# A change to a kernel

A Trainium2 kernel in raw Bass. Each change is traced through the code before it is run; then its result is given, and at the end why.

## The inputs

From the reference program:

~~~python
D_MODEL = 1024
BATCH = 1
SEQ = 512
DEPTH = 2
DEC_BATCH = 8
DEC_SEQ = 4
PAST_LEN = 2048
PAGE_SIZE = 128
HEAD_DIM = 64
EPS = 1e-6
ROPE_THETA = 10000.0
NEG_INF = -1e30
BIG = 1e9
FOX_HEADS = 8
FOX_WIDTH = FOX_HEADS * HEAD_DIM
FOX_QBLOCK = 128
FOX_GATE_BIAS = 4.0
POOL_WINDOWS = (2, 4, 8, 16)
POOL_GROUPS = len(POOL_WINDOWS)
POOL_WIDTH = D_MODEL - FOX_WIDTH
POOL_GROUP_CH = POOL_WIDTH // POOL_GROUPS
POOL_BUF = max(POOL_WINDOWS) - 1
AB_IN = 3 * FOX_WIDTH + FOX_HEADS + POOL_WIDTH
NSA_HEADS = D_MODEL // HEAD_DIM
NSA_KV_HEADS = 4
NSA_KV_WIDTH = NSA_KV_HEADS * HEAD_DIM
NSA_BRANCHES = 3
NSA_IN = NSA_HEADS * HEAD_DIM + 6 * NSA_KV_WIDTH + NSA_BRANCHES * NSA_HEADS
CMP_BLOCK = 32
CMP_STRIDE = 16
CMP_HIDDEN = 256
SEL_BLOCK = 64
SEL_TOPK = 16
WINDOW = 512
NSA_QBLOCK = 32
D_FF = ((8 * D_MODEL + 3 * 256 - 1) // (3 * 256)) * 256
N_AB = (DEPTH + 1) // 2
N_NSA = DEPTH // 2
kernel_name = 'fox_pool_nsa_adaln_decoder_step'
~~~

The reference program's inputs, by name, type and shape:

~~~text
x_prompt: float32 [1, 512, 1024]
x_sample: float32 [8, 4, 1024]
cache_fox_k: float32 [1, 160, 128, 8, 64]
cache_fox_v: float32 [1, 160, 128, 8, 64]
cache_fox_logf: float32 [1, 160, 128, 8]
state_pool: float32 [1, 8, 15, 512]
cache_nsa_kc: float32 [1, 160, 128, 4, 64]
cache_nsa_vc: float32 [1, 160, 128, 4, 64]
cache_nsa_ks: float32 [1, 160, 128, 4, 64]
cache_nsa_vs: float32 [1, 160, 128, 4, 64]
state_nsa_kw: float32 [1, 8, 512, 4, 64]
state_nsa_vw: float32 [1, 8, 512, 4, 64]
page_table: int32 [8, 16]
c_prompt: float32 [1, 1024]
c_sample: float32 [8, 1024]
w_mod: float32 [2, 1024, 6144]
b_mod: float32 [2, 6144]
norm_mix: float32 [2, 1024]
norm_ffn: float32 [2, 1024]
w_up: float32 [2, 1024, 5632]
w_down: float32 [2, 2816, 1024]
ab_w_in: float32 [1, 1024, 2056]
ab_b_fgate: float32 [1, 8]
ab_q_norm: float32 [1, 64]
ab_k_norm: float32 [1, 64]
ab_pool_map: float32 [1, 4, 128, 128]
ab_pool_scale: float32 [1, 512]
ab_w_out: float32 [1, 1024, 1024]
nsa_w_in: float32 [1, 1024, 2608]
nsa_b_gate: float32 [1, 48]
nsa_q_norm: float32 [1, 64]
nsa_k_norm: float32 [1, 3, 64]
nsa_cmp_pos_k: float32 [1, 32, 64]
nsa_cmp_w1_k: float32 [1, 2048, 256]
nsa_cmp_w2_k: float32 [1, 256, 64]
nsa_cmp_pos_v: float32 [1, 32, 64]
nsa_cmp_w1_v: float32 [1, 2048, 256]
nsa_cmp_w2_v: float32 [1, 256, 64]
nsa_w_out: float32 [1, 1024, 1024]
~~~

## The kernel

This version passes the check below. Parts that the changes do not touch are left out, as marked.

~~~python
from contextlib import ExitStack, contextmanager
import numpy as np
import concourse.bass as bass
from concourse import mybir
F32 = mybir.dt.float32
I32 = mybir.dt.int32
U32 = mybir.dt.uint32
F32R = mybir.dt.float32r
ALU = mybir.AluOpType
ACT = mybir.ActivationFunctionType
AX = mybir.AxisListType
ds = bass.ds
P = 128
D = 1024
KD = D // P
TP = 512
NB = 8
TS = 4
NS = NB * TS
NT = TP + NS
HALF = NT // 2
PT_TILES = TP // P
PAST = 2048
PAGE = 128
HD = 64
# ... lines 26 to 29 left out
FH = 8
DFF = 2816
KF = DFF // P
NSA_BR = 3
STRIDE = 16
CPP = PAGE // STRIDE
RUN = 16
NCMP = PAST // STRIDE - 1
NCMP_P = TP // STRIDE - 1
NSEL = PAST // 64 + 1
POOLW = (2, 4, 8, 16)
SCALE = HD ** -0.5
GELU_C = 0.7978845608028654
SLOT = 4096
# ... lines 44 to 50 stand in the diff
def take(engine, semaphore, value=1):
    engine.wait_ge(semaphore, value)
    engine.sem_clear(semaphore)
class Chain:
# ... lines 55 to 60 left out
class Kernel:
# ... lines 62 to 67 left out
    def stage(self):
# ... lines 69 to 73 left out
        with ExitStack() as held:
            def sb(name, shape, dt=F32):
                return held.enter_context(nc.sbuf_tensor(f"{name}_{number}", shape, dt))
            def sem(name):
                made.append(semaphores.enter_context(nc.semaphore(f"{name}_{number}")))
                return made[-1]
# ... lines 80 to 97 left out
    def keep(self, name, shape, dt=F32):
        return self.top.enter_context(self.nc.sbuf_tensor(name, shape, dt))
    def setup(self, early_sem):
        nc, i = self.nc, self.i
        self.ps = self.top.enter_context(nc.psum_tensor("ps", [P, 8, 512], F32))
        ps = self.ps
        self.CN = self.keep("CN", [P, CONST])
        off = [0]
        def part(n):
            off[0] += n
            return self.CN[:, off[0] - n:off[0]]
        self.ident, self.bd, self.rot, self.after, self.dmask = (part(P) for _ in range(5))
# ... lines 110 to 112 left out
        self.ones = part(P)
        self.cmask = part(PT_TILES * NCMP_P).rearrange("p (i c) -> p i c", i=PT_TILES)
        self.cvalid = part(1)
        self.overlap = part(NSEL)
        self.sel8 = part(NS)
        self.pmod = part(1)
        self.VT = self.keep("VT", [P, P])
        self.CT = self.keep("CT", [P, 82])
        self.X = self.keep("X", [P, KD, NT])
        self.H = self.keep("H", [P, KD, NT])
        self.mod = self.keep("mod", [P, 2, 48, 9])
        self.ids = self.keep("ids", [P, 3, NB], U32)
        self.CV = self.keep("CV", [P, KD, 32])
# ... lines 126 to 132 stand in the diff
        with self.stage() as (sb, sem):
# ... lines 134 to 200 stand in the diff
                    self.mod_turn(pe, work, 0)
# ... lines 202 to 229 stand in the diff
            if pad:
                held.enter_context(self.nc.sbuf_tensor(name + "_pad", [P, pad // 4], F32))
            return held.enter_context(self.nc.sbuf_tensor(name, shape, F32))
    def mod_work(self, name, sem, MR, W, rounds, banks):
        d = dict(rounds=rounds, banks=banks, slots=W.shape[1], W=W, MR=MR)
        d["full"] = [sem(f"{name}_full{n}") for n in range(d["slots"])]
        return d | {x: sem(f"{name}_{x}") for x in ("used", "rows", "turned", "added")}
    def mod_load(self, engine, d, n):
        (l, r), k, s = d["rounds"][n // KD], n % KD, n % d["slots"]
        if n >= d["slots"]:
            engine.wait_ge(d["used"], n - d["slots"] + 1)
        engine.dma_start(d["W"][:, s, :], self.i["w_mod"][l, k * P:(k + 1) * P, r * 2048:(r + 1) * 2048]).then_inc(d["full"][s], 16)
    def mod_bite(self, pe, d, n):
        i, k, s = n // KD, n % KD, n % d["slots"]
        pe.wait_ge(d["full"][s], 16 * (n // d["slots"] + 1))
# ... lines 245 to 248 left out
    def mod_rows(self, act, d, i):
# ... lines 250 to 252 left out
        self.nc.scalar.copy(d["MR"], self.ps[:, d["banks"][i][0], :]).then_inc(d["rows"], 1)
    def mod_turn(self, pe, d, i):
        pe.wait_ge(d["rows"], i + 1)
# ... lines 256 to 266 left out
    def norm_tiles(self, sb, sem, l, which, spare, root=None):
        mod = self.mod
        if root is None:
            S, V, R = spare + [sb(x, [P, NT])[:, :] for x in ("S", "V", "R")[len(spare):]]
        else:
            S, V, R = None, None, root
# ... lines 273 to 277 left out
    SQUARES, SUM = 6, 7
    def square(self, act, n, k):
        if k >= 2:
            act.wait_ge(n["added"], k - 1)
        self.nc.scalar.activation(self.H[:, self.SQUARES if k else self.SUM, :], self.X[:, k, :], ACT.Square).then_inc(n["sq"], 1)
    def add_square(self, dve, link, n, k):
        dve.wait_ge(n["sq"], k + 1)
        link(self.nc.vector.tensor_tensor(self.H[:, self.SUM, :], self.H[:, self.SUM, :], self.H[:, self.SQUARES, :], ALU.add))
        dve.sem_inc(n["added"], 1)
    def root_act(self, act, n):
        nc, s = self.nc, n["sem"]
# ... lines 289 to 295 left out
        last.then_inc(n["sem"]["ms"], 1)
    def root_dve(self, dve, link, n, meanwhile):
        s, V = n["sem"], n["V"]
        dve.wait_ge(s["ms"], 1)
        link(self.nc.vector.tensor_scalar(V.rearrange("p (h n) -> p h n", h=2), self.ps[:, 0:2, 0:HALF], 1.0 / D, EPS, ALU.mult, ALU.add))
        dve.sem_inc(s["v"], 1)
        meanwhile()
        dve.wait_ge(s["r"], 1)
        newton(self.nc, link, n["R"], V, n["S"])
    def norm_act(self, act, n, XH, keep, meal=None, between={}):
        nc, H, s = self.nc, self.H, n["sem"]
# ... lines 307 to 320 left out
    def norm_pe(self, pe, n, meal=None):
# ... lines 322 to 330 left out
    def norm_dve(self, dve, link, n, XH, XL, cut_first, meal=None):
        nc, ps, X, H, s = self.nc, self.ps, self.X, self.H, n["sem"]
# ... lines 333 to 336 left out
        link(nc.vector.tensor_tensor(A[:, :, :], A[:, :, :], n["gain"].unsqueeze(2).to_broadcast([P, KD, 9]), ALU.mult))
# ... lines 338 to 344 left out
        dve.sem_inc(s["decode"], 1)
# ... lines 346 to 349 left out
        for k in range(KD):
            nc.vector.scalar_tensor_tensor(H[:, k, 0:TP], X[:, k, 0:TP], A[:, k, 0:1], R[:, 0:TP], ALU.mult, ALU.mult).then_inc(s["h"], 1)
            if k == 0:
                dve.wait_ge(s["x_high"], 1)
                nc.vector.tensor_tensor(XL[:, :, TP:NT], H[:, :, TP:NT], XH[:, :, TP:NT].bitcast(F32), ALU.subtract).then_inc(s["x_cut"], 1)
# ... lines 355 to 360 left out
        link(self.nc.vector.tensor_copy(hi, values))
        return self.nc.vector.tensor_tensor(lo, values, hi.bitcast(F32), ALU.subtract)
    def product(self, banks, w_hi, w_lo, x_hi, x_lo, first, last):
        for w, x, start, stop in ((w_hi, x_hi, first, False), (w_hi, x_lo, False, False), (w_lo, x_hi, False, last)):
# ... lines 365 to 377 stand in the diff
            tmp = sb("tmp" + name, [P, NS])
            n_ = self.norm_tiles(sb, sem, *norm, [out[:, 2 * blocks - x, :] for x in (1, 2, 3)], root) if norm else None
            full = [sem(f"w_full{s}") for s in range(raw_slots)]
            free = [sem(f"w_free{s}") for s in range(raw_slots)]
            cut = [sem(f"w_cut{s}") for s in range(2)]
            used = [sem(f"w_used{s}") for s in range(2)]
            done = [sem(f"mm_done{m}") for m in range(2)]
            pfree = [sem(f"ps_free{m}") for m in range(2)]
            dc, x_high, x_cut, slices = sem("dc"), sem("x_high"), sem("x_cut"), sem("w_slices")
# ... lines 387 to 392 stand in the diff
                def _(sp):
                    def load(j, part):
# ... lines 395 to 403 stand in the diff
                        beside.load(sp)
                    if more and meal:
                        more(sp)
                    for j in range(1, blocks):
                        for part in range(2):
                            take(sp, free[part % raw_slots])
                            load(j, part)
                    if more and not meal:
                        more(sp)
                    if beside:
                        beside.store(sp)
                if beside:
# ... lines 416 to 422 left out
                            pe.wait_ge(n_["sem"]["x_cut"], k + 2)
# ... lines 424 to 466 left out
                def _(act):
                    for m in range(2):
                        act.sem_inc(pfree[m], 1)
# ... lines 470 to 473 left out
                    for j in range(blocks):
                        for m in range(2 if residual is None else 0):
                            take(act, done[m])
                            if m == 1:
                                act.sem_inc(used[1], 1)
                            nc.scalar.copy(out[:, 2 * j + m, :].rearrange("p (h n) -> p h n", h=2),
                                           ps[:, 2 * m:2 * m + 2, 0:HALF]).then_inc(pfree[m], 1)
                        for m in range(2 if squares else 0):
                            act.wait_ge(sums["new"], 2 * j + m + 1)
                            self.square(act, sums, 2 * j + m)
                        if beside:
                            beside.scalar(act, j)
                @block.vector
                def _(dve):
# ... lines 488 to 490 left out
                            dve.wait_ge(x_high, k + 1)
                            nc.vector.tensor_tensor(XL[:, k, :], x[:, k, :], XH[:, k, :].bitcast(F32), ALU.subtract).then_inc(x_cut, 1)
                    def cut_first():
# ... lines 494 to 499 stand in the diff
                            k = slice(ks[0], ks[-1] + 1)
                            link(self.split(link, WH[:, 0, k, :], WL[:, 0, k, :], raw[:, k, :]))
                            dve.sem_inc(slices, 1)
                            if into is not None:
# ... lines 504 to 512 stand in the diff
                        dve.sem_inc(free[s], 1)
                    def add_block(c):
                        X, l, g = self.X, *residual
                        for m in range(2):
                            take(dve, done[m])
                            if m == 1:
                                dve.sem_inc(used[1], 1)
                            chunk = 2 * c + m
                            if squares and chunk >= 2:
                                self.add_square(dve, link, sums, chunk - 1)
                            gate = self.mod[:, l, ds(chunk + g, 1), 0:1].rearrange("p a b -> p (a b)")
                            gate_s = self.mod[:, l, ds(chunk + g, 1), 1:9].rearrange("p a b -> p (a b)")
                            for a, b, bank in ((0, HALF, 0), (HALF, TP, 1)):
                                xc = X[:, ds(chunk, 1), a:b].rearrange("p a n -> p (a n)")
                                nc.vector.scalar_tensor_tensor(xc, ps[:, 2 * m + bank, 0:b - a], gate, xc, ALU.mult, ALU.add)
                            link(nc.vector.tensor_tensor(tmp[:, :].rearrange("p (b t) -> p b t", b=NB),
                                                         ps[:, 2 * m + 1, TP - HALF:HALF].rearrange("p (b t) -> p b t", b=NB),
                                                         gate_s.unsqueeze(2).to_broadcast([P, NB, TS]), ALU.mult))
                            xs = X[:, ds(chunk, 1), TP:NT].rearrange("p a n -> p (a n)")
                            link(nc.vector.tensor_tensor(xs, xs, tmp[:, :], ALU.add))
                            dve.sem_inc(pfree[m], 1)
# ... lines 534 to 540 stand in the diff
                            cut_weights(0)
                        if residual is not None:
                            add_block(c)
                        if beside:
                            beside.vector(dve, link, c)
                    dve.sem_inc(used[1], 1)
                    if norm:
# ... lines 548 to 550 left out
                    if not (norm or made) and into is None:
                        cut_x(range(K))
# ... lines 553 to 556 left out
    def swiglu(self, l, meal=None, more=None):
        nc, ps, H = self.nc, self.ps, self.H
        up = self.i["w_up"][l].rearrange("(k p) (u n) -> p u k n", p=P, u=2)
        down = self.i["w_down"][l]
        with self.stage() as (_, sem_a):
            DOWN = H[:, :, :].rearrange("p k n -> p (k n)")[:, 0:KF // 2 * 256].rearrange("p (k n) -> p k n", k=KF // 2)
            down_in = sem_a("down_in")
            with self.stage() as (sb, sem):
                G = sb("G", [P, KF, NT])
# ... lines 566 to 573 left out
                silu, used = sem("up_silu"), seven.used
# ... lines 575 to 590 left out
                            pe.wait_ge(n_["sem"]["x_cut"], k + 2)
# ... lines 592 to 652 left out
                        seven.sums_of_x(dve, link, n_["sem"]["kept"])
# ... lines 654 to 676 left out
    def finish(self):
        nc, ps, X = self.nc, self.ps, self.X
        with self.stage() as (sb, sem):
            Y = sb("Y", [P, 5, D])
            tr, ev, st = sem("tr"), sem("ev"), sem("y_stored")
# ... lines 682 to 712 left out
class Seven:
    A11, A12, S1, A22, S2, S4, S3 = range(7)
    PLACES = 4, 7, 5, 6
    def __init__(self, kernel, sem, name, WH, WL, S, E, XH, XL, TH, TL, slots):
        self.k, self.nc, self.ps = kernel, kernel.nc, kernel.ps
        self.WH, self.WL, self.S, self.E, self.XH, self.XL, self.TH, self.TL = WH, WL, S, E, XH, XL, TH, TL
        H = kernel.H[:, :, :].rearrange("p k n -> p (k n)")
        self.slots = [x[:, 0:2048].rearrange("p (u k n) -> p u k n", u=2, k=KD) for x in slots + [H[:, 0:2048], H[:, 2048:4096]]]
        self.full = [sem(f"{name}_w_full{s}") for s in range(2)]
        self.high, self.cut, self.summed, self.done, self.kept, self.sums, self.used, self.x_sums, self.x_high, self.x_cut, self.dc = (
            sem(f"{name}_{x}") for x in ("w_high", "w_cut", "w_summed", "done", "kept", "sums", "used", "x_sums", "x_sums_high", "x_sums_cut", "dc"))
# ... lines 724 to 740 left out
    def eight(self, u, k, rows=(0, 1)):
# ... lines 742 to 827 left out
    FIRST, MID, END, LAST = slice(0, 1), slice(2, 5, 2), slice(5, 7), slice(1, 4, 2)
# ... lines 829 to 871 left out
    def add_right(self, dve, u, upper, lower):
# ... lines 873 to 877 left out
        self.nc.vector.tensor_tensor(lower, self.E[:, 1], self.bank(u, 0), ALU.add).then_inc(self.sums, 1)
    def add_left(self, dve, u, upper):
        dve.wait_ge(self.done, self.after(u, 5))
        self.nc.vector.tensor_tensor(upper, self.E[:, 0], self.bank(u, 1), ALU.add).then_inc(self.sums, 1)
class Forget:
    def __init__(self, kernel, PT, NC, EP):
        self.k, self.PT, self.NC, self.EP = kernel, PT, NC, EP
        self.sums = PT[:, 9, :]
        self.XF, self.L, self.A, self.M = (PT[0:FH, n, :] for n in (10, 11, 12, 13))
        self.G = PT[:, 14:16, :].rearrange("p c n -> p (c n)")[:, 0:NB * PAGE].rearrange("p (b t) -> p b t", b=NB)
    def tiles(self, sb, sem, norm):
        self.norm = norm["sem"]
        self.WF, self.WP, self.FB = sb("WF", [P, KD, FH]), sb("WP", [P, KD, 32]), sb("FB", [FH, 1])
        self.LT, self.TOT, self.SAME = sb("LT", [P, 5, FH]), sb("TOT", [P, NB]), sb("SAMEf", [P, 32])
        self.w_in, self.w_made, self.pre, self.copied, self.reduced, self.x, self.soft, self.lf, self.tr, self.ev, self.st, self.tot, self.cr, self.ac = (
            sem("fg_" + n) for n in ("w_in", "w_made", "pre", "copied", "reduced", "x", "soft", "lf", "tr", "ev", "st", "tot", "cross", "act"))
        self.past = [sem(f"logf_past{b}") for b in range(NB)]
    def load(self, sp):
        sp.dma_start(self.WF[:, :, :], self.k.i["ab_w_in"][:, 2048:2056].rearrange("(k p) n -> p k n", p=P)).then_inc(self.w_in, 16)
# ... lines 897 to 902 left out
    def gather(self, pool):
        pool.wait_ge(self.norm["x_cut"], KD + 1)
        for b in range(NB):
            pool.indirect_dma_start(out=self.G[:, b, :], out_offset=None, in_=self.k.i["cache_fox_logf"],
                                    in_offset=bass.IndirectOffsetOnAxis(ap=self.k.ids[:, 0, b:b + 1], axis=0)).then_inc(self.past[b], 16)
# ... lines 908 to 913 stand in the diff
                for k in range(KD):
                    a = k % 4
                    last = nc.tensor.matmul(ps[32 * a:32 * a + 32, 4 + n, 0:HALF], self.WP[:, k, :], k_.H[:, k, n * HALF:(n + 1) * HALF],
                                            start=(k < 4), stop=(k >= 4), skip_group_check=True)
            last.then_inc(self.pre, 1)
        if j == 2:
            pe.wait_ge(self.copied, 1)
            for n in range(2):
                last = nc.tensor.matmul(ps[0:FH, 4 + n, 0:HALF], self.SAME[:, 0:FH], self.sums[:, n * HALF:(n + 1) * HALF], start=True, stop=True)
            last.then_inc(self.reduced, 1)
        if j == 5:
# ... lines 925 to 928 left out
            last.then_inc(self.tr, 1)
            pe.wait_ge(self.tot, 1)
            nc.tensor.matmul(ps[:, 5, 0:NB], k_.after, self.TOT[:, :], start=True, stop=True).then_inc(self.cr, 1)
    def scalar(self, act, j):
        nc, ps = self.k.nc, self.k.ps
        if j == 1:
            act.wait_ge(self.pre, 1)
            nc.scalar.copy(self.sums.rearrange("p (h n) -> p h n", h=2), ps[:, 4:6, 0:HALF]).then_inc(self.copied, 1)
# ... lines 937 to 939 left out
            link(nc.scalar.activation(self.L, self.XF, ACT.Abs))
            link(nc.scalar.activation(self.L, self.L, ACT.Exp, scale=-1.0))
            nc.scalar.activation(self.L, self.L, ACT.Ln, bias=1.0).then_inc(self.soft, 1)
    def vector(self, dve, link, j):
# ... lines 944 to 949 stand in the diff
            nc.vector.tensor_copy(self.WP[:, :, 0:FH], self.WF[:, :, :]).then_inc(self.w_made, 1)
        if j == 3:
            dve.wait_ge(self.reduced, 1)
            link(nc.vector.tensor_scalar(XF.rearrange("p (h n) -> p h n", h=2), ps[0:FH, 4:6, 0:HALF], self.FB[:, 0:1], None, ALU.add))
            dve.sem_inc(self.x, 1)
            link(nc.vector.tensor_scalar(M, XF, 0.0, None, ALU.min))
        if j == 4:
            dve.wait_ge(self.soft, 1)
            link(nc.vector.tensor_tensor(A, M, L, ALU.subtract))
            dve.sem_inc(self.lf, 1)
            link(nc.vector.memset(M, 1.0))
            link(nc.vector.tensor_tensor_scan(NC[:, 0:TP], M[:, 0:TP], A[:, 0:TP], 0.0, ALU.mult, ALU.add))
# ... lines 962 to 967 left out
        if j == 5:
# ... lines 969 to 973 left out
            dve.sem_inc(self.tot, 1)
        if j == 6:
            dve.wait_ge(self.tr, 1)
# ... lines 977 to 983 left out
class Gates:
# ... lines 985 to 988 left out
        self.norm = norm["sem"]
        self.WG, self.BG, self.G, self.DG = sb("WG", [P, KD, self.M]), sb("BG", [self.M, 1]), sb("G", [self.M, NT]), sb("DGt", [self.M, self.M, NS])
        self.w_in, self.nb, self.pre, self.ex, self.g, self.tr, self.mm = (sem("bg_" + n) for n in ("w_in", "nb", "pre", "ex", "g", "tr", "mm"))
# ... lines 992 to 999 left out
        nc, ps, M = self.k.nc, self.k.ps, self.M
# ... lines 1001 to 1024 left out
    def vector(self, dve, link, j):
        nc, ps, M, G = self.k.nc, self.k.ps, self.M, self.G
# ... lines 1027 to 1036 left out
        if j == 5:
            dve.wait_ge(self.tr, 1)
            link(nc.vector.tensor_copy(self.GT[:, :, :], ps[:, 7, 0:PT_TILES * M].rearrange("p (t c) -> p t c", c=M)))
            first = self.GT[:, 0, :].rearrange("p (h r) -> p h r", r=NSA_BR)[:, :, 0]
# ... lines 1041 to 1043 left out
class Mixers(Kernel):
    def head_norm(self, PT, tiles, rope, loads=None, meal=None):
        nc, ps, CT = self.nc, self.ps, self.CT
        N = len(tiles)
        J = (N + 3) // 4
        gains = sorted(set(g for _, g in tiles))
        RING = 4
        spread_bank = (6, 0) if rope else (4, 0)
        with self.stage() as (sb, sem):
            SQ = sb("SQ", [P, RING, NT])
            V, R, T = sb("V", [P, NT]), sb("R", [P, NT]), sb("T", [P, NT])
            SUM, SPREAD, SAME = sb("SUM", [P, J, 32]), sb("SPREAD", [P, J, P]), sb("SAMEh", [P, 32])
            if rope:
                ROT, TA, TB = sb("ROT", [P, len(gains), P]), sb("TA", [P, 3, NT]), sb("TB", [P, 2, NT])
            made, sq, summed, v, ln, r, root, turned, b_done, rows, spread, scaled, added, dc = (sem("hn_" + n) for n in (
# ... lines 1059 to 1063 left out
            with nc.Block() as block:
# ... lines 1065 to 1081 left out
                def _(pe):
                    def sums(j):
# ... lines 1084 to 1174 left out
    def to_tokens(self, PT, first, n, TOK, ring):
        nc, ps = self.nc, self.ps
        with self.stage() as (sb, sem):
            tr, ev = sem("tok_tr"), [sem("tok_ev_act"), sem("tok_ev_dve")]
# ... lines 1179 to 1209 left out
    def store_tokens(self, sp, TOK, stores, st):
        o, count = self.o, 0
        for name, c, width, row in stores:
            sp.dma_start(o[name + "_p"][0, 0].rearrange("(t p) h d -> p t (h d)", p=P), TOK[:, 0:4, c:c + width]).then_inc(st, 16)
            rows = o[name + "_s"][0].rearrange("b t h d -> b t (h d)")
# ... lines 1215 to 1221 left out
    def pooling(self, PT, meal, NC, bias):
        nc, ps, i, o, H = self.nc, self.ps, self.i, self.o, self.H
        EX, NE = POOLW[-1] - 1, POOLW[-1] - 1 + TS
        with self.stage() as (sb, sem):
# ... lines 1226 to 1229 left out
            ld, tr, ev, mm, st, dc, dd, made = (sem("pl_" + n) for n in ("ld", "tr", "ev", "mm", "st", "dc", "d", "made"))
# ... lines 1231 to 1320 left out
class PastAttention:
    R, PAGES, QUARTERS, SLOTS, BY_SP, FIRST = FH * TS, PAST // PAGE, 4, 7, 2, 5
    S, TURN, OUT, STATS = 4, 5, 6, 7
    SPREAD, SUM, NEW = 128, 129, 192
    def __init__(self, kernel, sb, sem, PT, TOK, NC, EP, first, stored, valued):
        R = self.R
        self.rows_free = ((stored, 64), (valued, 1))
        self.rows = TOK[:, 0:PT_TILES, :].rearrange("p t c -> p (t c)").rearrange("p (s a f) -> p s a f", s=2, a=self.QUARTERS)
        self.k, self.PT, self.NC, self.EP, self.first = kernel, PT, NC, EP, first
# ... lines 1330 to 1340 left out
        self.const_in = sem("fd_const")
        self.sp_full, self.pool_full = ([sem(f"fd_{n}_full{s}") for s in range(self.SLOTS)] for n in ("sp", "pool"))
# ... lines 1343 to 1361 left out
        pages = self.k.i["cache_fox_k"] if kind == "k" else self.k.i["cache_fox_v"][0].rearrange("n t h d -> n t (h d)")
# ... lines 1363 to 1396 left out
        nc, ps, R, PER, QUARTERS = self.k.nc, self.k.ps, self.R, self.PER, self.QUARTERS
# ... lines 1398 to 1487 left out
        nc, ps = self.k.nc, self.k.ps
# ... lines 1489 to 1522 left out
    def dve(self, dve):
        nc, ps, H, R = self.k.nc, self.k.ps, self.k.H, self.R
        QUARTERS, PT, QBA, SAME, NM, RS, SN, ROW, LEAST, W, O = self.QUARTERS, self.PT, self.QBA, self.SAME, self.NM, self.RS, self.SN, self.ROW, self.LEAST, self.W, self.O
        link = Chain(dve, self.dc)
# ... lines 1527 to 1599 left out
class Attention(Mixers):
    def prompt_tiles(self, sb, sem, n_units, key_slots, fixed=None):
# ... lines 1602 to 1609 left out
    def prompt_attention(self, T, sems, groups, heads, keysets, outs, setup_dve, store, beside=None, values_act=None):
        nc, ps = self.nc, self.ps
        QS, P3, PTB, NM, RC, O, T2, ID, MASK, KT, PC = (T[n] for n in ("QS", "P3", "PTB", "NM", "RC", "O", "T", "ID", "MASK", "KT", "PC"))
        S_BANKS, T_BANKS, O_BANKS, COMBINE = (2, 1, 1, 4) if beside else (4, 2, 2, 6)
        T_BANK, O_BANK = S_BANKS, S_BANKS + T_BANKS
# ... lines 1615 to 1638 left out
        for k, K in enumerate(keysets):
# ... lines 1640 to 1654 left out
        with nc.Block() as block:
# ... lines 1656 to 1659 left out
            def _(pe):
# ... lines 1661 to 1664 left out
                for step in range(steps):
# ... lines 1666 to 1669 left out
                    if kind == "unit":
# ... lines 1671 to 1677 left out
                        KH, KL = KT[keysets[G["keyset"]]["slot"]]
# ... lines 1679 to 1692 left out
                            pe.wait_ge(sems["added"], adds[done])
# ... lines 1694 to 1730 left out
            def _(act):
# ... lines 1732 to 1735 left out
                for step in range(steps):
                    for k in (key_at[0] if step == 0 else []) + key_at.get(step + 1, []):
                        K = keysets[k]
# ... lines 1739 to 1773 left out
            def _(dve):
# ... lines 1775 to 1784 left out
                for step in range(steps):
                    for k in key_at.get(step, ()):
                        K = keysets[k]
                        KH, KL = KT[K["slot"]]
# ... lines 1789 to 1806 left out
                    if n is not None and units[n][1] == PT_TILES - 1:
                        g = units[n][0]
                        G = groups[g]
                        rows = ps[:, O_BANK + g % O_BANKS, 0:PT_TILES * (HD + 1)].rearrange("p (i x) -> p i x", x=HD + 1)
# ... lines 1811 to 1821 left out
                                dve.wait_ge(sems["added"], adds[g] - 2)
# ... lines 1823 to 1830 left out
            def _(pool):
# ... lines 1832 to 1834 left out
                for step in range(steps):
# ... lines 1836 to 1842 left out
                            pool.wait_ge(sems["added"], summed)
# ... lines 1844 to 1850 left out
                    if n is not None and units[n][1] == PT_TILES - 1 and not groups[units[n][0]]["first"]:
                        g = units[n][0]
                        G = groups[g]
# ... lines 1854 to 1856 left out
                            pool.wait_ge(sems["added"], summed)
# ... lines 1858 to 1860 left out
                        nc.gpsimd.tensor_tensor(dst, dst, T2[:, adds[g] % 2, :, :], ALU.add).then_inc(sems["added"], 1)
# ... lines 1862 to 1865 left out
    def fox_prompt(self, PT, TOK, NC, EP, bias, first, store, stored):
        nc, H = self.nc, self.H
        with self.stage() as (sb, sem):
# ... lines 1869 to 1872 left out
            def ones(dve, link):
                nc.vector.memset(VE[:, :, :, HD:HD + 1], 1.0).then_inc(sems["values_dve"], 1)
            def values(act):
                nc.scalar.copy(VE[:, :, :, 0:HD], TOK[:, 0:PT_TILES, 512:1024].rearrange("p j (h d) -> p j h d", h=FH)).then_inc(sems["values_act"], 1)
# ... lines 1877 to 1884 left out
            self.prompt_attention(T, sems, groups, heads, keysets, [H[:, c, 0:TP] for c in range(4)], ones, lambda sp: past.sp(sp, store), past, values)
    def gather(self, pool, table, col, where, dst, loaded):
        self.nc.gpsimd.indirect_dma_start(out=dst, out_offset=None, in_=where,
                                          in_offset=bass.IndirectOffsetOnAxis(ap=table[:, col:col + 1], axis=0)).then_inc(loaded, 16)
    def start_out(self, sp, w, first):
        sp.dma_start(first[0], w[0:4 * P, 0:256].rearrange("(k p) n -> p k n", p=P)).then_inc(first[1], 16)
    def fox_layer(self, late):
        def loads(sp):
            for n in range(3):
                self.mod_load(sp, late, n)
        with self.stage() as (sb0, sem0):
            first = sb0("RAWout", [P, 4, 256])[:, :, :], sem0("out_in")
            self.fox_mixer(first)
            self.linear("out", self.i["ab_w_out"][0], KD, 4, self.H, residual=(0, 16), first=first, more=loads, squares=True)
    def fox_mixer(self, first):
        nc = self.nc
        with self.stage() as (sb, _):
# ... lines 1902 to 1914 stand in the diff
                                lambda sp: self.store_tokens(sp, TOK, [("fox_k", 0, 512, 0), ("fox_v", 512, 512, 0)], stored), stored)
class Trunk(Attention):
    def nsa_loads(self, sp, W1, W2, PR, w_in, copied):
        i, o = self.i, self.o
        keep = 512 - TS
        for v, n in enumerate("kv"):
# ... lines 1921 to 1926 left out
    def prepare_compression(self, W1, W2, PB, PR, w_in, PT, TOK, QS, KN, VN, VE, meal):
        nc, ps = self.nc, self.ps
        with self.stage() as (sb, sem):
            PC, ROW = sb("PC", [P, 2, 16, 32]), sb("ROW", [P, 2 * 256])
            tr, ev, mm, zero = (sem("cw_" + n) for n in ("tr", "ev", "mm", "zero"))
# ... lines 1932 to 1980 left out
    def cmp_pairs(self, engine, s, c, v, PT, parity):
        for g in range(4):
            rows = slice((g % 2) * HD, (g % 2 + 1) * HD)
# ... lines 1984 to 2023 left out
        nc, ps = self.nc, self.ps
# ... lines 2025 to 2039 left out
        nc, ps, n = self.nc, self.ps, TP // STRIDE
# ... lines 2041 to 2075 left out
    def nsa_prompt(self, PT, VE, GT, KCP, VCP, store):
        nc, H = self.nc, self.H
        with self.stage() as (sb, sem):
            T, sems = self.prompt_tiles(sb, sem, 16 * NSA_BR * PT_TILES, [TP, TP, NCMP_P + 1] * 2)
            VE_C, CM = sb("VE_C", [P, 4, HD + 1]), sb("CMr", [P, PT_TILES, NCMP_P + 1], F32R)
# ... lines 2081 to 2092 left out
            for gp in range(2):
# ... lines 2094 to 2098 left out
                for r in range(4):
                    for e in range(2):
                        own, other = slice(e * HD, (e + 1) * HD), slice((1 - e) * HD, (2 - e) * HD)
                        g, head = 2 * gp + e, gp * 8 + 4 * e + r
                        for n, branch in enumerate((1, 2, 0)):
                            value = (lambda j, v=4 * n + g: VE[:, j, v, :]) if n < 2 else (lambda j, g=g: VE_C[:, g, :])
                            groups.append(dict(head=len(heads), keyset=base + 3 * e + n, n_keys=TP if n < 2 else NCMP_P, chunk=gp * 4 + r, e=e,
                                               first=n == 0, closes=e == 1 and n == 2, gate=GT[:, :, head * NSA_BR + branch], bias=None, mask=CM,
# ... lines 2107 to 2114 left out
    def nsa_compress(self, W0, w0_full, W2, PB, KC, VC, KS, ks_full, recent):
        nc, ps, i = self.nc, self.ps, self.i
        PAGES, KU, QU = PAST // PAGE, 8, 4
# ... lines 2118 to 2120 left out
        SLOTS = 2
# ... lines 2122 to 2133 left out
        RAW = KS[:, :, :, :].rearrange("p s n f -> p s (n f)")
        with self.stage() as (sb, sem):
# ... lines 2136 to 2139 left out
            full = [sem(f"cc_full{n}") for n in range(SLOTS)]
# ... lines 2141 to 2146 left out
            def pages(engine, r, first, signal):
# ... lines 2148 to 2165 left out
            with nc.Block(no_gpsimd_drain=True) as block:
# ... lines 2167 to 2191 left out
                def _(pe):
                    def project(j):
# ... lines 2194 to 2198 left out
                        if v == 0:
                            for g in range(4):
                                rows, columns = slice(g % 2 * HD, g % 2 * HD + HD), slice(g // 2 * P, g // 2 * P + P)
# ... lines 2202 to 2342 left out
    def nsa_decode(self, QS, KN, VN, GB, KC, VC, KS, ks_full, KW0, kw0_full, MASK, WM, const_in, first):
        nc, ps, i, H = self.nc, self.ps, self.i, self.H
        PAGES, WT, PAIRS = PAST // PAGE, 512 // P, NB // 2
# ... lines 2346 to 2800 left out
~~~

## The check

Each version is built for the chip and then run in the instruction-level simulator with its race detector on. The run must end, and the outputs must be finite and agree with the reference within bounds. A version can fail by a data race, a semaphore race, a deadlock, NaN or inf, wrong values, a read of memory that it has not written, or a refusal by the build. The simulator fills memory that was never written with NaN and refuses most reads of bytes that still belong to an earlier tile.

## Change 1, to the kernel above

~~~diff
--- before.py
+++ after.py
@@ -44,7 +44,7 @@
 EARLY = 112416
 LATE = 63616
 WEIGHTS = 136448
-FIRST = 94000
+FIRST = 98432
 CONST = 6 * P + 2 * NT + 4 * RUN + PT_TILES * NCMP_P + 1 + NSEL + NS + 1
 def meal_tile(tile):
     return tile[:, 0:512], tile[:, 512:].rearrange("p (s n) -> p s n", n=2048)
@@ -126,7 +126,9 @@
         self.pages = self.keep("pages", [1, NB * PAST // PAGE], I32)
         self.n_pages = i["cache_fox_k"].shape[0]
         self.root = self.beyond("Rfirst", [P, NT], EARLY - 4 * NT)[:, :]
-        self.first_in = self.beyond("RAWfirst", [P, 4, 256], FIRST)[:, :, :], early_sem("first_in")
+        self.first = self.beyond("RAWfirst", [P, 2, 4, 256], FIRST)[:, :, :, :]
+        self.first_in = [early_sem(f"first_in{n}") for n in range(2)]
+        self.const_in = early_sem("const_in")
         self.early = self.mod_work("me", early_sem, *meal_tile(self.beyond("Wearly", [P, 512 + 6 * 2048], EARLY)),
                                    [(0, 1), (0, 2), (1, 0)], [(7, 2), (6, 3), (7, 4)])
         X, VT, CT, CN = self.X, self.VT, self.CT, self.CN
@@ -134,67 +136,83 @@
             R1, R2 = sb("R1", [P, P]), sb("R2", [82, P])
             XR = sb("XR", [P, 5, D])
             PG, PF = sb("PG", [P, NB], I32), sb("PF", [P, 3, NB])
-            vec_in, x_in, c_in, pg_in = sem("vec_in"), sem("x_in"), sem("c_in"), sem("pg_in")
+            vec_in, x_in, c_in, pg_in, pmod_in = sem("vec_in"), sem("x_in"), sem("c_in"), sem("pg_in"), sem("pmod_in")
             silu, tr, xev, dc, vectors = sem("silu"), sem("tr"), sem("xev"), sem("dc"), sem("vectors")
             sums = {x: sem("x_" + x) for x in ("sq", "added")}
             root = dict(V=sb("V", [P, NT])[:, :], S=sb("S", [P, NT])[:, :], R=self.root, sem={x: sem("n_" + x) for x in ("ms", "v", "ln", "r")})
             work = self.mod_work("mod", sem, *meal_tile(sb("Wmod", [P, 512 + 8 * 2048])), [(0, 0)], [(4, 6)])
-            n_vec = 15
+            n_vec = 11
+            ones = 5 * P + 2 * NT + 4 * RUN
+            pmod = ones + P + PT_TILES * NCMP_P + 1 + NSEL + NS
+            def first_weights(sp, part):
+                sp.dma_start(self.first[:, part, :, :], i["ab_w_in"][part * 4 * P:(part + 1) * 4 * P, 0:256]
+                             .rearrange("(k p) n -> p k n", p=P)).then_inc(self.first_in[part], 16)
             with nc.Block() as block:
                 @block.sync
                 def _(sp):
-                    sp.dma_start(self.pages[:, :], i["page_table"].rearrange("(o b) n -> o (b n)", o=1)).then_inc(vec_in, 16)
-                    sp.dma_start(CN[:, :], i["const"][:, 0:CONST]).then_inc(c_in, 16)
-                    sp.dma_start(R1[0:96, :], i["b_mod"].rearrange("l (c p) -> (l c) p", p=P)).then_inc(vec_in, 16)
-                    sp.dma_start(R1[96:112, :], i["norm_mix"].rearrange("l (c p) -> (l c) p", p=P)).then_inc(vec_in, 16)
-                    sp.dma_start(R1[112:128, :], i["norm_ffn"].rearrange("l (c p) -> (l c) p", p=P)).then_inc(vec_in, 16)
-                    sp.dma_start(R2[0:8, :], i["c_prompt"].rearrange("b (c p) -> (b c) p", p=P)).then_inc(vec_in, 16)
-                    sp.dma_start(R2[8:72, :], i["c_sample"].rearrange("b (c p) -> (b c) p", p=P)).then_inc(vec_in, 16)
-                    sp.dma_start(R2[72:76, :], i["ab_pool_scale"].rearrange("o (c p) -> (o c) p", p=P)).then_inc(vec_in, 16)
-                    gains = [i["ab_q_norm"], i["ab_k_norm"], i["nsa_q_norm"]]
-                    gains += [i["nsa_k_norm"][0, n:n + 1, :] for n in range(NSA_BR)]
-                    for n, gain in enumerate(gains):
-                        sp.dma_start(R2[76 + n:77 + n, :].rearrange("o (e d) -> o e d", e=2),
-                                     gain.unsqueeze(1).to_broadcast([1, 2, HD])).then_inc(vec_in, 16)
-                    sp.dma_start(XR[0:NS, 4, :], i["x_sample"].rearrange("b t d -> (b t) d")).then_inc(vec_in, 16)
-                    sp.dma_start(XR[:, 0:4, :], i["x_prompt"][0].rearrange("(i p) d -> p i d", p=P)).then_inc(vec_in, 16)
+                    sp.dma_start(CN[:, 0:P], i["const"][:, 0:P]).then_inc(c_in, 16)
+                    sp.dma_start(XR[:, 0:4, :], i["x_prompt"][0].rearrange("(i p) d -> p i d", p=P)).then_inc(x_in, 16)
+                    sp.dma_start(XR[0:NS, 4, :], i["x_sample"].rearrange("b t d -> (b t) d")).then_inc(x_in, 16)
+                    sp.dma_start(CN[:, ones:ones + P], i["const"][:, ones:ones + P]).then_inc(c_in, 16)
                     for n in range(KD):
                         self.mod_load(sp, work, n)
-                    sp.dma_start(self.first_in[0], i["ab_w_in"][0:4 * P, 0:256].rearrange("(k p) n -> p k n", p=P)).then_inc(self.first_in[1], 16)
-                    for n in range(6):
+                    first_weights(sp, 0)
+                    for n in range(2):
+                        self.mod_load(sp, self.early, n)
+                    first_weights(sp, 1)
+                    sp.dma_start(CN[:, P:ones], i["const"][:, P:ones]).then_inc(self.const_in, 16)
+                    sp.dma_start(CN[:, ones + P:pmod - 1], i["const"][:, ones + P:pmod - 1]).then_inc(self.const_in, 16)
+                    for n in range(2, 6):
                         self.mod_load(sp, self.early, n)
                 @block.gpsimd
                 def _(pool):
                     pool.dma_start(PG[:, :], i["page_table_t"].unsqueeze(1).to_broadcast([P // CPP, CPP, NB])).then_inc(pg_in, 16)
                 @block.scalar
                 def _(act):
+                    act.dma_start(R2[0:8, :], i["c_prompt"].rearrange("b (c p) -> (b c) p", p=P)).then_inc(vec_in, 16)
+                    act.dma_start(R2[8:72, :], i["c_sample"].rearrange("b (c p) -> (b c) p", p=P)).then_inc(vec_in, 16)
+                    act.dma_start(R1[0:96, :], i["b_mod"].rearrange("l (c p) -> (l c) p", p=P)).then_inc(vec_in, 16)
+                    act.dma_start(R1[96:112, :], i["norm_mix"].rearrange("l (c p) -> (l c) p", p=P)).then_inc(vec_in, 16)
+                    act.dma_start(R1[112:128, :], i["norm_ffn"].rearrange("l (c p) -> (l c) p", p=P)).then_inc(vec_in, 16)
+                    act.dma_start(R2[72:76, :], i["ab_pool_scale"].rearrange("o (c p) -> (o c) p", p=P)).then_inc(vec_in, 16)
+                    for n, gain in ((0, i["ab_q_norm"]), (1, i["ab_k_norm"]), (2, i["nsa_q_norm"]), (3, i["nsa_k_norm"][0])):
+                        rows = gain.shape[0]
+                        act.dma_start(R2[76 + n:76 + n + rows, :].rearrange("o (e d) -> o e d", e=2),
+                                      gain.unsqueeze(1).to_broadcast([rows, 2, HD])).then_inc(vec_in, 16)
+                    act.dma_start(self.pages[:, :], i["page_table"].rearrange("(o b) n -> o (b n)", o=1)).then_inc(vec_in, 16)
+                    act.dma_start(CN[:, pmod - 1:pmod + 1], i["const"][:, pmod - 1:pmod + 1]).then_inc(pmod_in, 16)
                     act.wait_ge(vec_in, 16 * n_vec)
                     nc.scalar.activation(R2[0:72, :], R2[0:72, :], ACT.Silu).then_inc(silu, 1)
+                    act.wait_ge(tr, 1)
+                    nc.scalar.activation(self.H[:, :, TP:NT], ps[:, 1, 0:KD * NS].rearrange("p (k n) -> p k n", k=KD), ACT.Square).then_inc(sums["sq"], 1)
                     for k in range(KD):
-                        act.wait_ge(xev, KD + 1)
-                        self.square(act, sums, k)
+                        act.wait_ge(tr, k + 2 + (k >= 6))
+                        nc.scalar.activation(self.H[:, k, 0:TP], ps[:, 2 + k % 6, :], ACT.Square).then_inc(sums["sq"], 1)
                     self.root_act(act, root)
                     self.mod_rows(act, work, 0)
                 @block.tensor
                 def _(pe):
-                    pe.wait_ge(c_in, 16)
-                    pe.wait_ge(vec_in, 16 * n_vec)
-                    nc.tensor.transpose(ps[:, 0, 0:P], R1[:, :], self.ident)
+                    pe.wait_ge(c_in, 32)
+                    pe.wait_ge(x_in, 32)
                     for k in range(KD):
                         last = nc.tensor.transpose(ps[:, 1, k * NS:(k + 1) * NS], XR[0:NS, 4, k * P:(k + 1) * P], self.ident[0:NS, 0:NS])
                     last.then_inc(tr, 1)
                     for k in range(KD):
+                        if k == 6:
+                            pe.wait_ge(vec_in, 16 * n_vec)
+                            pe.wait_ge(silu, 1)
+                            nc.tensor.transpose(ps[:, 0, 0:P], R1[:, :], self.ident)
+                            nc.tensor.transpose(ps[:, 0, P:P + 82], R2[:, :], self.ident[0:82, 0:82]).then_inc(tr, 1)
                         if k >= 6:
-                            pe.wait_ge(xev, k - 5)
+                            pe.wait_ge(xev, k - 4)
+                            pe.wait_ge(sums["sq"], k - 4)
                         for t in range(4):
                             last = nc.tensor.transpose(ps[:, 2 + k % 6, t * P:(t + 1) * P], XR[:, t, k * P:(k + 1) * P], self.ident)
                         last.then_inc(tr, 1)
-                    pe.wait_ge(silu, 1)
-                    nc.tensor.transpose(ps[:, 0, P:P + 82], R2[:, :], self.ident[0:82, 0:82]).then_inc(tr, 1)
                     pe.wait_ge(vectors, 1)
                     for n in range(3):
                         self.mod_bite(pe, work, n)
-                    pe.wait_ge(sums["added"], KD - 1)
+                    pe.wait_ge(sums["added"], 1)
                     self.root_pe(pe, root)
                     for n in range(3, KD):
                         self.mod_bite(pe, work, n)
@@ -202,28 +220,38 @@
                 @block.vector
                 def _(dve):
                     link = Chain(dve, dc)
+                    def square_sum(k):
+                        dve.wait_ge(sums["sq"], k + 2)
+                        link(nc.vector.tensor_tensor(self.H[:, self.SUM if k == KD - 1 else 0, :], self.H[:, 0, :], self.H[:, k, :], ALU.add))
+                    def vectors_out():
+                        dve.wait_ge(tr, 8)
+                        nc.vector.tensor_copy(VT[:, :], ps[:, 0, 0:P])
+                        nc.vector.memset(self.CV[:, :, :], 0.0)
+                        link(nc.vector.tensor_copy(CT[:, :], ps[:, 0, P:P + 82]))
+                        link(nc.vector.tensor_copy(self.CV[:, :, 0:9], CT[:, 0:72].rearrange("p (v k) -> p k v", k=KD)))
+                        dve.sem_inc(vectors, 1)
+                    def small():
+                        for c in (76, 78):
+                            nc.vector.tensor_scalar(CT[:, c:c + 1], CT[:, c:c + 1], SCALE, None, ALU.mult)
+                        dve.wait_ge(pg_in, 16)
+                        dve.wait_ge(pmod_in, 16)
+                        link(nc.vector.tensor_copy(PF[:, 0, :], PG[:, :]))
+                        link(nc.vector.tensor_scalar(PF[:, 0, :], PF[:, 0, :], float(CPP), self.pmod, ALU.mult, ALU.add))
+                        link(nc.vector.tensor_scalar(PF[:, 1, :], PF[:, 0, :], 2.0, None, ALU.mult))
+                        link(nc.vector.tensor_scalar(PF[:, 2, :], PF[:, 1, :], 1.0, None, ALU.add))
+                        link(nc.vector.tensor_copy(self.ids[:, :, :], PF[:, :, :]))
+                    dve.wait_ge(tr, 1)
+                    nc.vector.tensor_copy(X[:, :, TP:NT], ps[:, 1, 0:KD * NS].rearrange("p (k n) -> p k n", k=KD)).then_inc(xev, 1)
                     for k in range(KD):
-                        dve.wait_ge(tr, k + 2)
+                        if k == 6:
+                            vectors_out()
+                        dve.wait_ge(tr, k + 2 + (k >= 6))
                         nc.vector.tensor_copy(X[:, k, 0:TP], ps[:, 2 + k % 6, :]).then_inc(xev, 1)
-                    nc.vector.tensor_copy(X[:, :, TP:NT], ps[:, 1, 0:KD * NS].rearrange("p (k n) -> p k n", k=KD)).then_inc(xev, 1)
-                    dve.wait_ge(tr, KD + 2)
-                    nc.vector.tensor_copy(VT[:, :], ps[:, 0, 0:P])
-                    nc.vector.memset(self.CV[:, :, :], 0.0)
-                    link(nc.vector.tensor_copy(CT[:, :], ps[:, 0, P:P + 82]))
-                    link(nc.vector.tensor_copy(self.CV[:, :, 0:9], CT[:, 0:72].rearrange("p (v k) -> p k v", k=KD)))
-                    dve.sem_inc(vectors, 1)
-                    for c in (76, 78):
-                        nc.vector.tensor_scalar(CT[:, c:c + 1], CT[:, c:c + 1], SCALE, None, ALU.mult)
-                    dve.wait_ge(pg_in, 16)
-                    dve.wait_ge(c_in, 16)
-                    link(nc.vector.tensor_copy(PF[:, 0, :], PG[:, :]))
-                    link(nc.vector.tensor_scalar(PF[:, 0, :], PF[:, 0, :], float(CPP), self.pmod, ALU.mult, ALU.add))
-                    link(nc.vector.tensor_scalar(PF[:, 1, :], PF[:, 0, :], 2.0, None, ALU.mult))
-                    link(nc.vector.tensor_scalar(PF[:, 2, :], PF[:, 1, :], 1.0, None, ALU.add))
-                    link(nc.vector.tensor_copy(self.ids[:, :, :], PF[:, :, :]))
-                    for k in range(1, KD):
-                        self.add_square(dve, link, sums, k)
-                    self.root_dve(dve, link, root, lambda: None)
+                        if k >= 2:
+                            square_sum(k - 1)
+                    square_sum(KD - 1)
+                    dve.sem_inc(sums["added"], 1)
+                    self.root_dve(dve, link, root, small)
                     self.mod_add(dve, work, 0)
     def beyond(self, name, shape, pad):
         with ExitStack() as held:
@@ -365,13 +393,13 @@
             for n in range(2):
                 mm = self.nc.tensor.matmul(self.ps[:, banks + n, 0:HALF], w, x[:, n * HALF:(n + 1) * HALF], start=start, stop=stop)
         return mm
-    def linear(self, name, w, K, blocks, x=None, out=None, residual=None, norm=None, first=None, meal=None, more=None, beside=None, squares=False, root=None, into=None):
+    def linear(self, name, w, K, blocks, x=None, out=None, residual=None, norm=None, first=None, meal=None, more=None, beside=None, squares=False, root=None, into=None, loaded=None):
         nc, ps = self.nc, self.ps
         KL = K // 2
         made = isinstance(x, tuple)
         raw_slots = 2 if K == KD else 1
         with self.stage() as (sb, sem):
-            RAW = sb("RAW" + name, [P, raw_slots, KL, 256])
+            RAW = None if loaded else sb("RAW" + name, [P, raw_slots, KL, 256])
             WH, WL = sb("WH" + name, [P, 2, KL, 256], F32R), sb("WL" + name, [P, 2, KL, 256], F32R)
             XH = x[0] if made else sb("XH" + name, [P, K, NT], F32R)
             XL = x[1] if made else sb("XL" + name, [P, K, NT], F32R) if into is None else into
@@ -387,6 +415,8 @@
             GROUPS = [range(a, min(a + 4, KL)) for a in range(0, KL, 4)]
             if beside:
                 beside.tiles(sb, sem, n_)
+            if loaded:
+                RAW = sb("RAW" + name, [P, raw_slots, KL, 256])
             sums = {x: sem("x_" + x) for x in ("new", "sq", "added")} if squares else None
             with nc.Block() as block:
                 @block.sync
@@ -395,9 +425,9 @@
                         s = part % raw_slots
                         sp.dma_start(RAW[:, s, :, :], w[part * KL * P:(part + 1) * KL * P, ds(j * 256, 256)]
                                      .rearrange("(k p) n -> p k n", p=P)).then_inc(full[s], 16)
-                    for s in range(raw_slots):
+                    for s in range(0 if loaded else raw_slots):
                         sp.sem_inc(free[s], 1)
-                    for part in range(1 if first else 0, 2):
+                    for part in range(2 if loaded else 1 if first else 0, 2):
                         take(sp, free[part % raw_slots])
                         load(0, part)
                     if beside:
@@ -494,6 +524,8 @@
                         raw = first[0] if first else RAW[:, 0, :, :]
                         if first:
                             dve.wait_ge(first[1], 16)
+                        elif loaded:
+                            dve.wait_ge(loaded[0], 16)
                         else:
                             take(dve, full[0], 16)
                         for ks in GROUPS:
@@ -504,9 +536,12 @@
                                 cut_x(ks)
                         if not first:
                             dve.sem_inc(free[0], 1)
-                    def cut_weights(part):
+                    def cut_weights(part, there=None):
                         s = part % raw_slots
-                        take(dve, full[s], 16)
+                        if there is None:
+                            take(dve, full[s], 16)
+                        else:
+                            dve.wait_ge(there, 16)
                         take(dve, used[part])
                         link(self.split(link, WH[:, part, :, :], WL[:, part, :, :], RAW[:, s, :, :]))
                         dve.sem_inc(cut[part], 1)
@@ -534,7 +569,7 @@
                             if squares:
                                 dve.sem_inc(sums["new"], 1)
                     def round_(c, more):
-                        cut_weights(1)
+                        cut_weights(1, loaded[1] if loaded and c == 0 else None)
                         if into is not None and c == 0:
                             cut_x(range(KL, K))
                         if more:
@@ -908,6 +943,7 @@
     def tensor(self, pe, j):
         nc, ps, k_ = self.k.nc, self.k.ps, self.k
         if j == 1:
+            pe.wait_ge(k_.const_in, 32)
             pe.wait_ge(self.w_made, 1)
             pe.wait_ge(self.norm["kept"], KD)
             for n in range(2):
@@ -944,6 +980,7 @@
         nc, ps, k = self.k.nc, self.k.ps, self.k
         XF, A, L, M, NC, EP, G, TOT, LT = self.XF, self.A, self.L, self.M, self.NC, self.EP, self.G, self.TOT, self.LT
         if j == 0:
+            dve.wait_ge(k.const_in, 32)
             nc.vector.tensor_reduce(self.SAME[:, :], k.ident.rearrange("p (a r) -> p r a", a=4), AX.X, ALU.add)
             link(nc.vector.memset(self.WP[:, :, :], 0.0))
             dve.wait_ge(self.w_in, 32)
@@ -1902,13 +1939,13 @@
             NC, EP = sb("NC", [FH, NT]), sb("EP", [P, NB, PAGE])
             with self.stage() as (sb2, sem2):
                 PT, stored = sb2("PT", [P, 16, NT]), sem2("tok_stored")
-                self.linear("in", self.i["ab_w_in"], KD, 8, out=PT, norm=(0, 0), meal=(self.early, 0, 4, 4), first=self.first_in, root=self.root,
-                            more=lambda sp: [self.mod_load(sp, self.early, n) for n in range(6, 10)], beside=Forget(self, PT, NC, EP))
+                self.linear("in", self.i["ab_w_in"], KD, 8, out=PT, norm=(0, 0), meal=(self.early, 0, 2, 2), loaded=self.first_in, root=self.root,
+                            more=lambda sp: [self.mod_load(sp, self.early, n) for n in range(6, 8)], beside=Forget(self, PT, NC, EP))
                 TOK = sb2("TOK", [P, 5, 1024])
                 bias = (sb2("B3", [P, TP], F32R)[:, :], sb2("SELB", [P, FH, P], F32R)[:, :, :],
                         sb2("IDr", [P, P], F32R)[:, :], sb2("MASKr", [P, P], F32R)[:, :])
                 self.head_norm(PT, [(t, 76 + t // 4) for t in range(8)], False,
-                               lambda sp: [self.mod_load(sp, self.early, n) for n in range(10, 19)], (self.early, 4, 13))
+                               lambda sp: [self.mod_load(sp, self.early, n) for n in range(8, 19)], (self.early, 2, 13))
                 self.to_tokens(PT, 4, 8, TOK, 6)
                 self.pooling(PT, (self.early, 13), NC, bias)
                 self.fox_prompt(PT, TOK, NC, EP, bias, first,
~~~

### Trace

1. Hunks in order.
- `FIRST` 94000 → 98432.
- `self.first` becomes `[P, 2, 4, 256]`, with semaphores `first_in0`, `first_in1`, `const_in`.
- Setup: constants split over `c_in`, `const_in`, `pmod_in`; vectors move to the ACT queue with `n_vec = 11`; squares read PSUM banks 1 to 7 directly; sums fold in `H[:, 0]`; `tr`, `xev`, `sq`, `added` are renumbered.
- `linear` gains `loaded`: `RAW` is allocated last, initial loads are skipped, two waits change.
- `Forget` waits on `const_in` (PE j=1, DVE j=0).
- `fox_mixer`: meal 0..2, loads 6..7 and 8..18.

2. Does `RAW` land on `RAWfirst`? Bytes from the end of the kept tiles: RAWout 4096, NC 2176, EP 4096, PT 34816 give 45184. WH and WL 8192 each give 61568. XH and XL 17408 each give 96384. tmp 128 gives 96512. The printed `A` uses fit one `[P, KD, 9]` tile, 288, giving 96800; its allocation is left out. Forget adds WF 256, WP 1024, FB 4 (32 if padded), LT 160, TOT 32, SAME 128, which is 1632, giving 98432. That equals `FIRST` exactly, so under this reading the alias is exact. The end, 106624, lies below root at 112416 − 2176 = 110240.

3. Do setup tiles reach the early region? R1 512, R2 512, XR 20480, PG 32, PF 96, V and S 4352, Wmod 51200 make 77184, below 98432. The region is clear.

4. Who writes `RAW` before the first read? The bytes are written under the name `self.first`: `first_weights(sp, 0)` and `(sp, 1)`. DVE reads them as `RAW[:, 0]` after `dve.wait_ge(loaded[0], 16)` and as `RAW[:, 1]` after `dve.wait_ge(there, 16)`. Both layouts are 4×256 floats per part. The bytes are written; whether ownership is tracked by tensor name for raw allocations is not printed. This stays as a risk.

5. Ring handshakes in `linear`. `range(0 if loaded ...)` gives no initial free, and `range(2, 2)` gives no load. `cut_first` has `first` None, so `free[0]` is raised; the cut of part 1 raises `free[1]`. At j=1 SP takes each, loads, and raises `full[s]`, and DVE takes it for later blocks. For block 0 no `full` is taken. Counts balance, and each overwrite follows the DVE read.

6. `vec_in`: c_prompt, c_sample, b_mod, norm_mix, norm_ffn and pool_scale are six, the gains four, pages one: 11. The last gain has 3 rows into R2[79:82], so rows 76 to 81 are full. `x_in` has two DMAs and the wait is 32; `c_in` has two and the wait is 32. All waits ask for the full sum, which the Trainium skill's page on DMA requires for landed data.

7. Constant ranges: [0,P), [ones,ones+P), [P,ones), [ones+P,pmod−1), [pmod−1,pmod+1). `pmod+1` equals CONST: 5P+2NT+4RUN+P+PT_TILES*NCMP_P+1+NSEL+NS+1. Nothing is missing or doubled. `small` waits for `pmod_in` before reading `self.pmod`.

8. Later constant readers. PE in setup reads ident and ones behind `c_in`. Forget's DVE waits for `const_in` at j=0; PE waits at j=1, before `k_.after` at j=5. Stages after "in" begin behind that block. The bodies of `mod_turn` and `norm_pe` are left out; if they read only ident and ones they are covered.

9. `tr` by hand: sample 1; k=0..5 give 2..7; vectors 8; k=6 gives 9; k=7 gives 10. Both readers wait for `k + 2 + (k >= 6)`: 2, 7, 9, 10. `vectors_out` waits for 8. The numbers fit.

10. Bank reuse. At k=6 PE waits `xev` ≥ 2 and `sq` ≥ 2: sample plus k=0, so bank 2 is free of both readers. At k=7 it waits for 3 and 3, so bank 3 is free. For `mod_bite` into bank 4, PE waits for `vectors`; DVE raises it after `square_sum(4)`, which waited for `sq` ≥ 6, so ACT has finished k=0..4. Banks 4 and 6 (k=2 and k=4) are both clear. Root banks 0 and 1: bank 0 was read before `vectors`, and bank 1 was the first read of both engines.

11. Deadlock at k=6? PE needs `vec_in`, `silu`, `xev` 2, `sq` 2. ACT issues `silu` before its squares and depends only on DMAs. DVE at k=5 needs `sq` 6, which needs `tr` 7, already given. `vectors_out` needs `tr` 8. Nothing closes a cycle.

12. The sum: `square_sum(1)` waits for `sq` ≥ 3 and adds H[1] to H[0]. A middle trip, k=4, waits for 6. The last waits for 9 and writes H[7] = H[0] + H[7], and `SUM` is 7. ACT wrote the 32 sample columns of all chunks first, so full rows are ready. Each step is linked. `added` is raised once and PE waits for 1. The values are the same fp32 sum.

13. ACT and DVE read the same bank at once: ACT `ps[:, 2 + k % 6, :]` and DVE `ps[:, 2 + k % 6, :]` wait on the same `tr`, with nothing between them; bank 1 likewise. The Trainium skill's PSUM page counts two reads from different engines in one bank and quadrant as a collision on the chip. Two reads conflict in no bytes, so an ordinary race check orders neither; a bank check that counts reads would stop here, in setup. This is the largest exposure.

14. `small` now runs inside `root_dve`, after `sem_inc(s["v"])`. It touches CT columns, PF and ids, none used by root. CT was written under a link. `mod_add` follows as before, with VT copied long before.

15. Meal: six loads 0..5 in setup, then 6 and 7 need `used` 1 and 2, which bites 0 and 1 give. head_norm loads 8..18 need `used` up to 13, and its meal runs 2..13. The handoff at 2 is continuous. The inner use of the fourth meal field is left out.

16. Weighing. Counts, ranges and the PSUM rewrites close. Open are the read-read bank sharing (B, met first if checked) and the alias of `RAW` over `RAWfirst` (G if ownership goes by name). The riskiest new access is DVE's read of `RAW[:, 0]`, ordered by `dve.wait_ge(loaded[0], 16)` and placed by `FIRST = 98432`. The forecast is that it passes, with B the likelier failure.

Verdict before the run: it passes the check (chance of passing: 66 in 100).

### Result

The version read memory that it had not written, or went out of bounds.

~~~text
RuntimeError: Attempt to read data for sbuf tensor RAWin_6 (id: 47) accessed memory that's potentially conflicting with
  - RAWfirst (line 260, 
~~~

## Trying a fix

Step 4 found it. `RAWin_6` is `linear`'s `RAW`, read in `cut_first` and round 0's `cut_weights(1, ...)`; `RAWfirst`, created by `beyond`'s return at line 260, still owns the bytes that `first_weights` wrote. Both first reads must go through `self.first`.

~~~diff
--- before.py
+++ after.py
@@ -522,5 +522,5 @@
                             nc.vector.tensor_tensor(XL[:, k, :], x[:, k, :], XH[:, k, :].bitcast(F32), ALU.subtract).then_inc(x_cut, 1)
                     def cut_first():
-                        raw = first[0] if first else RAW[:, 0, :, :]
+                        raw = first[0] if first else (self.first if loaded else RAW)[:, 0, :, :]
                         if first:
                             dve.wait_ge(first[1], 16)
@@ -544,5 +544,5 @@
                             dve.wait_ge(there, 16)
                         take(dve, used[part])
-                        link(self.split(link, WH[:, part, :, :], WL[:, part, :, :], RAW[:, s, :, :]))
+                        link(self.split(link, WH[:, part, :, :], WL[:, part, :, :], (RAW if there is None else self.first)[:, s, :, :]))
                         dve.sem_inc(cut[part], 1)
                         dve.sem_inc(free[s], 1)
~~~

Both early halves are now read under the name that wrote them, and from block 1 onward `RAW` is written by its own loads before each read. Shapes, the `free` handshake and every space total stay as they were. If the placement by `FIRST` is not exact, a block 1 load could overlap the unread second half or another tile. A later fault in the changed constants or meal could also surface, but the traced counts close, so passing is likely. Chance of passing: 80 in 100.

The patched version failed with a data race.

~~~text
PsumBankConflict: PSUM bank conflict (core 0): Activation READ(ps) and the earlier DVE READ(ps) both use PSUM bank 1, partitions 0-31, and nothing orders them: the earlier instruction is DVE instruction #1 and engine Activation is only synchronized with DVE instructions through #0. Two engines may not access one 2048-byte PSUM bank within the same 32-partition quadrant at the same time, reads included and whether or not their bytes overlap (here partitions 0-127 on DVE and 0-127 on Activation): the bank is one single-ported RAM per partition and the hardware does not arbitrate. On trn2 the NEFF runs to completion and NRT reports TRAINIUM_NC_ERROR_TYPE_PSUM_COLLISION (NRT_EXEC_COMPLETED_WITH_ERR, code 1004), a colliding read can return corrupted data and a colliding Activation or DVE write is mostly dropped; measured for every pairing of a PE write, an Activation read or write and a DVE read or write in one block, clean across quadrants and across banks. Order the two with a semaphore wait, or put them on different banks. (neuron-cc's scheduler fences such pairs, in a pass concourse d
~~~

### A second try, on top of the first

The unwritten-read refusal no longer shows; what shows now is the shared bank of step 13. After `tr` reaches 1, ACT squares `ps[:, 1, 0:KD * NS]` while DVE copies the same bank into `X`. The message names Activation READ and the earlier DVE READ, bank 1; quadrant 0-31 is hit, and each read spans partitions 0-127. Nothing in ACT's program waits for that copy. The change set this off by replacing the wait on `xev` before `square` with waits on `tr` alone. The eight chunks repeat it in banks 2 to 7, again at k=6 and 7. ACT must follow DVE on every bank. `xev` already counts those copies: 1 for the sample, then k + 2 for chunk k. Waiting for it in ACT closes all nine pairs; making DVE follow ACT would need nine waits as well, but in the engine that also folds the sums.

~~~diff
--- before.py
+++ after.py
@@ -185,7 +185,9 @@
                     nc.scalar.activation(R2[0:72, :], R2[0:72, :], ACT.Silu).then_inc(silu, 1)
                     act.wait_ge(tr, 1)
+                    act.wait_ge(xev, 1)
                     nc.scalar.activation(self.H[:, :, TP:NT], ps[:, 1, 0:KD * NS].rearrange("p (k n) -> p k n", k=KD), ACT.Square).then_inc(sums["sq"], 1)
                     for k in range(KD):
                         act.wait_ge(tr, k + 2 + (k >= 6))
+                        act.wait_ge(xev, k + 2)
                         nc.scalar.activation(self.H[:, k, 0:TP], ps[:, 2 + k % 6, :], ACT.Square).then_inc(sums["sq"], 1)
                     self.root_act(act, root)
~~~

Each square now starts after DVE's copy from its bank, and PE rewrites banks 2 and 3 only after both readers. No cycle arises: DVE raises `xev` to k + 2 before `square_sum(k - 1)` waits for `sq` k + 1, and that square needs only `xev` k + 1. PE's waits at k=6 and k=7 ask for earlier counts. What remains is a hidden fault in the moved constants or the shifted meal, whose bodies are partly left out, so passing is likely. Chance of passing: 84 in 100.

The patched version passed the check.

The run confirms both repairs together under the check; neither was passed alone, and the patched version was not run on a chip. The first patch changes only the name through which the two early halves are read: if `RAW` stands exactly at `FIRST`, which rests in part on left-out lines, the addresses are the same and it satisfies only the ownership check. The second patch cures the bank collision: each ACT square follows DVE's copy from that bank. It gives up the overlap of the two reads, while the squares still come from PSUM. Later `RAW` loads still lie over `RAWfirst`, so `FIRST` still has to agree with the stage's layout.

## Why change 1 failed

The first rule comes from the stated check: most reads of bytes that still belong to an earlier tile are refused, even if those bytes hold the wanted data. Before the change, part 0 was read through `first[0]`, the handle that was written, and part 1 was loaded into `RAW` itself.

The second rule is in the Trainium skill's PSUM page: two engines that access one bank in one 32-partition quadrant at once collide, reads included. Before the change, ACT squared `X` in SBUF after waiting for `xev`, so its squares read no PSUM.

On a chip the ownership fault is probably harmless (not run): the printed sizes, plus an inferred 288-byte `A`, put `RAW` at 98432, equal to `FIRST`, with the same layout. The bank fault is not: by the same page a colliding read can return wrong data and the run ends with an error status.

The trace in hindsight. Step 4 saw that the bytes are written "under the name `self.first`" and read as `RAW[:, 0]`, then left ownership as a "risk"; step 16 still forecast a pass. The check's text settles it before the run.

Step 2's 98432 recounts correctly, given its inferred `A`, but equal addresses answer only the chip's question.

Step 3 is miscounted. `Wmod` is (512 + 16384) × 4 = 67584 bytes, so setup needs 93568 bytes in all. The region is still clear, by 4864 bytes.

Step 11 has a harmless slip: `sq` 6 comes from ACT's square of k=4, which waits for `tr` 6, not 7. Its conclusion that no cycle closes holds.

Step 13 was right about the hazard, and the check does count reads. It was wrong only about the order of the reports: the ownership refusal in `linear` came first, and the bank conflict in setup showed once that was mended. Two open faults, each with a printed rule against it, did not support 66 in 100.

To carry over. When a preload is consumed through a second allocation placed over the same bytes, check that the reader uses the tensor that was written: matching addresses and a correct semaphore wait do not satisfy a checker that tracks ownership. When two engines read one PSUM bank in the same 32-partition quadrant after the same wait, order the reads or move one to another bank or quadrant, even where a read changes no byte.
